# A change to a kernel

A Trainium2 kernel in raw Bass. Each change is traced through the code before it is run; then its result is given, and at the end why.

## The inputs

From the reference program:

~~~python
D_MODEL = 1024
BATCH = 1
SEQ = 512
DEPTH = 1
S5_GROUPS = 16
S5_GROUP_DIM = 16
S5_WIDTH = S5_GROUPS * S5_GROUP_DIM
S5_STATE = 64
S5_DT_MIN = 1e-3
S5_DT_MAX = 1e-1
MLSTM_HEADS = 4
MLSTM_HEAD_DIM = 96
MLSTM_WIDTH = MLSTM_HEADS * MLSTM_HEAD_DIM
MLSTM_CHUNK = 128
CONV_WIDTH = 4
FOX_HEADS = 6
FOX_HEAD_DIM = 64
FOX_WIDTH = FOX_HEADS * FOX_HEAD_DIM
FOX_BLOCK = 128
N_BRANCHES = 3
FFN_HIDDEN = -(-8 * D_MODEL // (3 * 256)) * 256
EPS = 1e-6
IN_SIZES = (S5_WIDTH,
            MLSTM_WIDTH,
            MLSTM_WIDTH,
            MLSTM_WIDTH,
            MLSTM_HEADS,
            MLSTM_HEADS,
            FOX_WIDTH,
            FOX_WIDTH,
            FOX_WIDTH,
            FOX_HEADS,
            N_BRANCHES * D_MODEL)
N_IN = S5_WIDTH + 3 * MLSTM_WIDTH + 2 * MLSTM_HEADS + 3 * FOX_WIDTH + FOX_HEADS + N_BRANCHES * D_MODEL
kernel_name = 'hybrid_s5_mlstm_fox_adaln'
~~~

The reference program's inputs, by name, type and shape:

~~~text
x: float32 [1, 512, 1024]
c: float32 [1, 1024]
mod_w: float32 [1, 1024, 6144]
mod_b: float32 [1, 6144]
norm1_g: float32 [1, 1024]
norm2_g: float32 [1, 1024]
w_in: float32 [1, 1024, 5646]
b_in: float32 [1, 5646]
s5_a_re: float32 [1, 16, 64]
s5_a_im: float32 [1, 16, 64]
s5_log_dt: float32 [1, 16]
s5_b_re: float32 [1, 16, 64, 16]
s5_b_im: float32 [1, 16, 64, 16]
s5_c_re: float32 [1, 16, 16, 64]
s5_c_im: float32 [1, 16, 16, 64]
s5_d: float32 [1, 256]
s5_w_glu: float32 [1, 256, 256]
mlstm_conv_w: float32 [1, 4, 384]
mlstm_conv_b: float32 [1, 384]
mlstm_wq: float32 [1, 4, 96, 96]
mlstm_wk: float32 [1, 4, 96, 96]
mlstm_norm_g: float32 [1, 384]
w_up_s5: float32 [1, 256, 1024]
w_up_mlstm: float32 [1, 384, 1024]
w_up_fox: float32 [1, 384, 1024]
w_out: float32 [1, 1024, 1024]
ffn_w1: float32 [1, 1024, 2816]
ffn_w3: float32 [1, 1024, 2816]
ffn_w2: float32 [1, 2816, 1024]
final_g: float32 [1024]
~~~

## The kernel

This version passes the check below. Parts that the changes do not touch are left out, as marked.

~~~python
import math
from contextlib import ExitStack
import concourse.bass as bass
from concourse import mybir
F32 = mybir.dt.float32
F32R = mybir.dt.float32r
I32 = mybir.dt.int32
ALU = mybir.AluOpType
ACT = mybir.ActivationFunctionType
AX = mybir.AxisListType
P = 128
D = 1024
KB = D // P
L = 512
# ... lines 15 to 18 left out
S5W, GD, NST = 256, 16, 64
NS5 = S5W // GD * NST // P
MH, MD = 4, 96
MW = MH * MD
FH, FD = 6, 64
# ... lines 24 to 38 left out
A_CHUNKS = ([("u", i) for i in range(2)] + [("mqk", i) for i in range(3)] + [("f", 0)]
# ... lines 40 to 58 left out
def build(nc, x, c, mod_w, mod_b, norm1_g, norm2_g, w_in, b_in, a_re, a_im, log_dt, b_re, b_im,
# ... lines 60 to 62 left out
    with es:
        base = (nc.sbuf_base + 127) // 128 * 128
        KiB = 1024
        def at(name, shape, dt, kib):
            return nc.alloc_sbuf_tensor_at(name, shape, dt, offset=base + int(kib * KiB))
        def sem(name):
            return es.enter_context(nc.semaphore(name))
# ... lines 70 to 79 left out
        ones = sm("ones", [P])
# ... lines 81 to 92 left out
        bq8 = sm("bq8", [3])
# ... lines 94 to 99 left out
        sel = sm("sel", [10], F32R)
# ... lines 101 to 104 left out
        emt = sm("emt", [NT, MH])
        mden = sm("mden", [2, NT])
        mrms = sm("mrms", [NT * MH])
        nmx = sm("nmx", [2])
        rsum = sm("rsum", [NT * FH])
        rinv = sm("rinv", [NT * FH])
# ... lines 111 to 133 left out
        pb = at("pb", [P, 2, L], F32, 111)
        xnT = at("xnT", [P, KB, L], F32, 99)
        hs = at("hs", [P, 2, L], F32, 121)
# ... lines 137 to 149 stand in the diff
        ctmp = at("ctmp", [P, L], F32, X + 11.5)
        tpos = at("tpos", [P, P], F32, X + 11.5)
        bT = at("bT", [P, 2, NS5, P], F32, X + 13.5)
        qr = at("qr", [MD, 2, L], F32, X + 13.5)
        kr = at("kr", [MD, 2, L], F32, X + 17.5)
        bpad = at("bpad", [P, 2, NS5, 4, 2, GD], F32, X + 21.5)
        pf = at("pf", [P, 2, L], F32, X + 21.5)
        pt = at("pt", [P, 2, L], F32, X + 25.5)
# ... lines 158 to 167 stand in the diff
        modB = at("modB", [P, 4, 2 * D], F32, Z)
        fcum = at("fcum", [10, L], F32, Z + 36.125)
        rows1 = at("rows1", [P, P], F32, Z + 36.125)
        rows2 = at("rows2", [P, P], F32, Z + 36.625)
        negm = at("negm", [MH, L], F32, Z + 38.125)
        bsrc = at("bsrc", [P, 2, NS5, GD], F32, Z + 38.125)
        bbar = at("bbar", [P, 2, NS5, GD], F32, Z + 39.125)
        nft = at("nft", [42, 2, L], F32R, Z + 40.125)
        negr = at("negr", [36, L], F32R, Z + 42.125)
        bx = at("bx", [P, 2, NS5, GD], F32, Z + 40.125)
        by = at("by", [P, 2, NS5, GD], F32, Z + 41.125)
        dy = at("dy", [P, 2, NS5, 32], F32, Z + 40.125)
        dx = at("dx", [P, 2, NS5, 32], F32, Z + 44.125)
        cdup = at("cdup", [P, 2, 2, 2, NST], F32, Z + 42.125)
        fo = at("fo", [P, FW], F32, Z + 44.125)
# ... lines 183 to 193 stand in the diff
                at("macc2", [P, D], F32, X + 21.5), at("macc3", [P, D], F32, 107)]
# ... lines 195 to 201 stand in the diff
        htm2 = at("htm2", [P, 4, L], F32, 131)
        whi4 = at("whi4", [P, 4, KB, P], F32R, 55)
        a_hi = at("a_hi", [P, NF, L], F32R, 71)
# ... lines 205 to 221 left out
        s_small = sem("small_weights_loaded")
# ... lines 223 to 247 left out
        s_xt = sem("x_transposed")
        s_xnc = sem("x_transposed_copied")
        s_hhi = sem("h_hi_ready")
# ... lines 251 to 256 stand in the diff
        s_tab = sem("s5_tables")
        s_bpad = sem("s5_b_placed")
# ... lines 259 to 285 left out
        s_cx = sem("conv_silu")
        s_vt = sem("v_transposed")
        s_vc = sem("v_copied")
        s_pad = sem("padding_zeroed")
        s_mqk = sem("mlstm_qk_product")
        s_mqkc = sem("mlstm_qk_copied")
        s_ms = sem("mlstm_scores")
        s_md = sem("mlstm_decay_arguments")
# ... lines 294 to 304 left out
        s_fs = sem("fox_scores")
# ... lines 306 to 370 left out
        PE_COLS = ((1280, 1792), (1792, 2048))
# ... lines 372 to 376 left out
        MQK_AT = [18 + 3 * h for h in range(MH)]
# ... lines 378 to 388 left out
        def _(sp_):
# ... lines 390 to 395 left out
            for k in range(KB):
                sp_.dma_start((modA, modB)[k // 4][:, k % 4], mod_w[k * P:(k + 1) * P, 0:2 * D]
                              ).then_inc(s_mod0[k], 16)
                if k == 1:
                    for src, n, r in ROWS1[5:]:
                        sp_.dma_start(rows1[r:r + n, :], src).then_inc(s_rows1, 16)
            for s in range(3):
                sp_.dma_start(raw[:, s], win_cols(*A_CHUNKS[s])).then_inc(w_loaded[s], 16)
            sp_.dma_start(bsrc[:, 0], b_re.rearrange("(i g) n p -> (g n) i p", g=2)).then_inc(s_s5w, 16)
            sp_.dma_start(bsrc[:, 1], b_im.rearrange("(i g) n p -> (g n) i p", g=2)).then_inc(s_s5w, 16)
            for q, src in enumerate((c_re, c_im)):
                for dup in range(2):
                    sp_.dma_start(cdup[:, q, :, dup, :], src.rearrange("(i g) p n -> (g p) i n", g=8)
                                  ).then_inc(s_s5w, 16)
            sp_.wait_ge(s_zero, 2)
            for c0, n, at0 in ((OFF_MF, MH, 0), (OFF_FF, FH, MH), (OFF_MI, MH, 32)):
# ... lines 412 to 418 stand in the diff
                    sp_.dma_start(wqk[p0:p1, 6 * q + e, :], src[h, d0:d0 + p1 - p0, :]).then_inc(s_small, 16)
            for s in range(4, NA):
                sp_.wait_ge(w_mm, s - 3)
                if s == S_F:
                    for c0, n, at0 in ((OFF_MF, MH, 0), (OFF_FF, FH, MH), (OFF_MI, MH, 32)):
# ... lines 424 to 426 left out
                else:
                    sp_.dma_start(raw[:, s % 4], win_cols(*A_CHUNKS[s])).then_inc(w_loaded[s % 4], 16)
                if s == 8:
                    sp_.wait_ge(s_evac, A_CHUNKS.index(("u", 1)) + 1)
                    for j in range(4):
# ... lines 432 to 437 stand in the diff
                        for b in range(4):
                            sp_.dma_start(y5[32 * b:32 * b + 32, :, j, :],
# ... lines 440 to 462 left out
            sp_.dma_start(gfin[:], final_g.rearrange("(a n) -> a n", a=1).broadcast_to([P, D])).then_inc(s_gf, 16)
# ... lines 464 to 486 left out
        def _(pool):
# ... lines 488 to 490 left out
            nc.gpsimd.memset(ones[:], 1.0).then_inc(s_const, 1)
# ... lines 492 to 498 left out
            nc.gpsimd.memset(wqk[:], 0.0).then_inc(s_pad, 1)
# ... lines 500 to 502 left out
            def link(ins):
                steps[0] += 1
                ins.then_inc(pool_step, 1)
                pool.wait_ge(pool_step, steps[0])
# ... lines 507 to 516 left out
            def decay():
# ... lines 518 to 520 left out
                ts(c_(PK), c_(PK), MAGIC, None, ALU.subtract)
# ... lines 522 to 535 left out
                T(c_(M4), c_(M4), c_(M4), ALU.mult).then_inc(s_mag, 1)
            pool.wait_ge(s_t3, 1)
            decay()
# ... lines 539 to 545 stand in the diff
                    dst = pm[:, PJ[j]:PJ[j] + P]
                    nc.gpsimd.affine_select(out=dst, in_=dst, compare_op=ALU.is_ge, fill=0.0, base=0,
                                            pattern=[[1, P]], channel_multiplier=-1).then_inc(s_mk, 1)
# ... lines 549 to 557 left out
            for k in H2_POOL:
                pool.wait_ge(s_hf, k + 1)
                T(h_lo[:, k], htm2[:, k % 4], h_hi[:, k].bitcast(F32), ALU.subtract).then_inc(s_hlop, 1)
# ... lines 561 to 569 left out
        def _(act):
            steps = [0]
            def link(ins):
                steps[0] += 1
                ins.then_inc(act_step, 1)
                act.wait_ge(act_step, steps[0])
# ... lines 576 to 579 left out
            act.dma_start(rows2[104:112, :].rearrange("i (j n) -> i j n", n=32),
                          s5_d.rearrange("(i n) -> i n", n=32).unsqueeze(1).broadcast_to([NS5, 4, 32])
                          ).then_inc(s_rows, 16)
            for src, n, r in ROWS1[:5]:
                act.dma_start(rows1[r:r + n, :], src).then_inc(s_rows1, 16)
# ... lines 585 to 592 left out
            A(rstd[:], ssq[:], ACT.Sqrt, bias=epst[:, 0:1], scale=1.0 / D).then_inc(s_std, 1)
            act.wait_ge(s_scal, 1)
            A(sp[:, SN], sp[:, TH], ACT.Sin).then_inc(s_trig, 1)
            A(sp[:, SH], sp[:, TH], ACT.Sin, scale=0.5).then_inc(s_trig, 1)
            def tables():
                act.wait_ge(s_ang, NS5)
                A(tab_s[:], tab_c[:], ACT.Sin, scale=TURN).then_inc(s_tab, 1)
                link(A(tab_c[:], tab_c[:], ACT.Abs))
                A(tab_c[:], tab_c[:], ACT.Sin, bias=halfpi[:, 0:1], scale=-TURN).then_inc(s_tab, 1)
            def hi(s):
# ... lines 603 to 605 left out
                if s == S_F:
                    A(w_high(s)[:, :, 0:10], raw[:, s % 4, :, 0:10], ACT.Copy)
                    A(w_high(s)[:, :, 32:36], raw[:, s % 4, :, 32:36], ACT.Copy).then_inc(w_hi, 1)
                else:
                    A(w_high(s), raw[:, s % 4], ACT.Copy).then_inc(w_hi, 1)
            def evac(s):
                kind, i = A_CHUNKS[s]
# ... lines 613 to 619 stand in the diff
                b = vec[:, vb:vb + 1]
                if kind == "u":
                    A(uj[:, i], src[:].rearrange("p (c j) -> p j c", j=4), ACT.Identity, bias=b).then_inc(s_evac, 1)
                elif kind in ("mqk", "fk"):
                    dst = {"mqk": mqk, "fk": kf}[kind]
                    A(dst[:, i], src[:], ACT.Identity, bias=b).then_inc(s_evac, 1)
                elif kind in ("mv", "fv"):
                    v = i + 3 * (kind == "fv")
                    if v >= 2:
                        act.wait_ge(s_vt, v - 1)
                    A(vtmp[:, v % 2], src[:], ACT.Identity, bias=b).then_inc(s_evac, 1)
                elif kind == "mo":
# ... lines 632 to 642 stand in the diff
                    if i == 12:
                        act.wait_ge(s_slabd, 4 * KB)
                    if i == 20:
# ... lines 646 to 648 left out
                    A(gates[:, i], src[:], ACT.Tanh, bias=hb[:, i:i + 1], scale=0.5).then_inc(s_evac, 1)
            def v_copy(v):
                act.wait_ge(s_vt, v + 1)
                src = ps[6][:].rearrange("p (t n) -> p t n", n=P)
                if v >= 3:
                    A(vf[:, :, (v - 3) * P:(v - 2) * P], src, ACT.Copy).then_inc(s_vc, 1)
                    return
                if v == 0:
                    act.wait_ge(s_mod1, 2)
                cuts = sorted({v * P, (v + 1) * P} | {m for m in range(0, MW, MD) if v * P < m < (v + 1) * P})
                for c0, c1 in zip(cuts, cuts[1:]):
# ... lines 660 to 665 stand in the diff
                if n >= 2:
                    act.wait_ge(s_fv, n - 1)
                A(pt[:, n % 2, 0:P * (t + 1)], ps[5][:, 0:P * (t + 1)], ACT.Copy).then_inc(s_fc, 1)
            def fox_exp(n):
                t, h = divmod(n, FH)
# ... lines 671 to 675 left out
                ln = P * (t + 1)
                A(pf[:, n % 2, 0:ln], ps[3 + n % 2][:, 0:ln], ACT.Exp, bias=nmx[:, n % 2:n % 2 + 1],
                  accum_out=rsum[:, n:n + 1]).then_inc(s_fe, 1)
            def fox_hi(t):
                act.wait_ge(s_foc, t + 1)
                A(yf_hi[:, :, t * P:(t + 1) * P], fox[:, :, t * P:(t + 1) * P], ACT.Copy).then_inc(s_yhi, 1)
            def row_copy(n):
                act.wait_ge(s_mrow, n + 1)
                ln = PE_COLS[n][1] - PE_COLS[n][0]
                A(modrow[:, n, 0:ln], ps[4 + n][0:1, 0:ln], ACT.Copy).then_inc(s_mrowc, 1)
            for k in range(KB):
                act.wait_ge(s_xt, k + 1)
                A(xnT[:, k], ps[k % 4][:], ACT.Copy).then_inc(s_xnc, 1)
# ... lines 689 to 692 left out
            for k in range(KB):
                act.wait_ge(s_modc, 2 + 2 * (k // 4))
                b, g = modc[:, k:k + 1], gs1[:, k:k + 1]
                if k % 2:
                    if k >= 3:
                        act.wait_ge(s_hlo, k - 1)
                    A(hs[:, 1], xnT[:, k], ACT.Identity, bias=b, scale=g).then_inc(s_hs, 1)
                A(h_hi[:, k], xnT[:, k], ACT.Identity, bias=b, scale=g).then_inc(s_hhi, 1)
            hi(2)
            hi(3)
            for t in range(1, S_F1):
# ... lines 704 to 711 left out
                if t == B_AT + 3:
                    act.wait_ge(s_bt, 4)
                    for g in range(4):
                        q, ut = divmod(g, 2)
                        A(bT[:, q, 4 * ut:4 * ut + 4, :].rearrange("p a b -> p (a b)"), ps[BT_BANK[g]][:],
                          ACT.Copy).then_inc(s_btc, 1)
                    blocks = bpad[:].rearrange("n q i j g p -> n (q i) j (g p)")
                    A(blocks[:, :, 0:3], blocks[:, :, 3:4].broadcast_to([P, 16, 3, 32]), ACT.Copy).then_inc(s_brep, 1)
                for ut in range(2):
                    if t == KM_AT[ut] + 3:
# ... lines 722 to 724 left out
                        for j in range(4):
                            ins = A(hkr[32 * j:32 * j + 32, 4 * ut:4 * ut + 4, 32 * j:P],
                                    lag[32 * j:32 * j + 32, :, 0:P - 32 * j], ACT.Copy)
                        ins.then_inc(s_kc, 1)
                if t == 16:
                    link(A(lf[:], fz[0:10, :], ACT.Abs))
                    link(A(lf[:], lf[:], ACT.Exp, scale=-1.0))
                    A(lf[:], lf[:], ACT.Ln, bias=1.0).then_inc(s_ln, 1)
# ... lines 733 to 735 left out
                if t in (10, 12, 14):
                    ci = (t - 10) // 2
                    act.wait_ge(s_conv, ci + 1)
                    if ci:
                        act.wait_ge(s_cx, ci)
                    A(ctmp[:], cx[:, ci], ACT.Tanh, scale=0.5).then_inc(s_convt, 1)
# ... lines 742 to 746 left out
                for h in range(MH):
                    a = MQK_AT[h]
                    if t == a + 3:
                        act.wait_ge(s_mqk, h + 1)
# ... lines 751 to 754 left out
                        A(qr[:, h % 2, :], ps[2][0:MD, :], ACT.Copy, scale=0.5).then_inc(s_mqkc, 1)
                        A(kr[:, h % 2, :], ps[5][0:MD, :], ACT.Copy, scale=0.5 * MD ** -0.5).then_inc(s_mqkc, 1)
# ... lines 757 to 761 left out
                for i in range(2):
                    if t == 33 + 2 * i:
                        act.wait_ge(s_glu, i + 1)
                        act.wait_ge(s_ymm, 2)
                        A(pb[:, i], ps[(2, 7)[i]][:], ACT.Tanh, scale=0.5).then_inc(s_glut, 1)
                if t == 36:
                    act.wait_ge(s_mvar, 1)
                    A(mrms[:], mrms[:], ACT.Sqrt, bias=epst[:, 0:1], scale=1.0 / MD).then_inc(s_mstd, 1)
                if t == 38:
                    act.wait_ge(s_y5, 2)
                    act.wait_ge(s_ms, NT * MH)
                    for i in range(2):
                        A(ys_hi[:, i].rearrange("p (c j) -> p j c", j=4), y5[:, i], ACT.Copy,
                          scale=0.5).then_inc(s_yhi, 1)
                if t == 42:
# ... lines 777 to 782 stand in the diff
                if 0 <= p < 12:
                    fox_exp(2 * p)
# ... lines 785 to 795 left out
                if 0 <= n < KB:
                    act.wait_ge(s_x2t, n + 1)
                    A(xT[:, n], ps[6][:], ACT.Copy).then_inc(s_x2c, 1)
                n = t - S_UP - 3
                if 0 <= n < KB:
                    for m in ([n - 1] if n else []) + ([n] if n == KB - 1 else []):
                        act.wait_ge(s_sum, 2 * (m + 1))
                        A(m_hi[:, m], mt[m % 2][:, 0], ACT.Copy, scale=0.5).then_inc(s_mhi, 1)
# ... lines 804 to 809 left out
            def scaled(n):
                A(x1g[:, n], xT[:, n], ACT.Copy, scale=gs2[:, n:n + 1]).then_inc(s_x1g, 1)
# ... lines 812 to 816 left out
            for n in range(S_F1 - 3 - S_OUT, KB):
                if n == KB - 1:
                    act.wait_ge(w_mm, S_F1 - 1)
                    for s in range(S_F1, S_F1 + 2):
                        act.wait_ge(w_loaded[s % 4], SLOT_LOADS[s])
                        A(whi4[:, s % 4], raw[:, s % 4], ACT.Copy).then_inc(w_hi, 1)
# ... lines 823 to 827 left out
            A(rstd[:], ps[5][:, 0:NT], ACT.Sqrt, bias=epst[:, 0:1], scale=1.0 / D).then_inc(s_std, 1)
            act.wait_ge(w_loaded[(S_F1 + 2) % 4], SLOT_LOADS[S_F1 + 2])
            A(whi4[:, (S_F1 + 2) % 4], raw[:, (S_F1 + 2) % 4], ACT.Copy).then_inc(w_hi, 1)
            for k in range(KB):
# ... lines 832 to 835 left out
                A(h_hi[:, k], htmp[:, k % 4], ACT.Identity, bias=b).then_inc(s_hf, 1)
# ... lines 837 to 839 left out
            A(whi4[:, s % 4], raw[:, s % 4], ACT.Copy).then_inc(w_hi, 1)
            def silu_pair(i, u):
# ... lines 842 to 845 left out
                A(a_hi[:, bass.ds(n, 1), :].rearrange("p a b -> p (a b)"), aa[:, u], ACT.Copy).then_inc(s_ahi, 1)
            with act.Fori(0, NF // 2 - 1) as i:
                for u in range(2):
                    silu_pair(i, u)
                    for w in range(2):
# ... lines 851 to 853 left out
                        A(whi4[:, s % 4], raw[:, s % 4], ACT.Copy).then_inc(w_hi, 1)
            def hi_w2(q):
# ... lines 856 to 859 left out
                A(whi4[:, s % 4, 0:nk], raw[:, s % 4, 0:nk], ACT.Copy).then_inc(w_hi, 1)
# ... lines 861 to 865 left out
            for n in (NF - 2, NF - 1):
# ... lines 867 to 870 left out
                A(a_hi[:, n], aa[:, u], ACT.Copy).then_inc(s_ahi, 1)
# ... lines 872 to 882 left out
            A(rstd[:], ps[6][:, 8:8 + NT], ACT.Sqrt, bias=epst[:, 0:1], scale=1.0 / D).then_inc(s_std, 1)
            for t in range(NT):
                act.wait_ge(s_std, 4)
                act.wait_ge(s_og, t + 1)
                A(otok[:, t, 0:512], otok[:, t, 0:512], ACT.Copy, scale=rstd[:, t:t + 1]).then_inc(s_oa, 1)
        @block.vector
        def _(dve):
            V = nc.vector
            steps = [0]
            def link(ins):
                steps[0] += 1
                ins.then_inc(dve_step, 1)
                dve.wait_ge(dve_step, steps[0])
# ... lines 896 to 911 left out
            def vectors():
# ... lines 913 to 916 left out
                V.tensor_scalar(bq8[:], vec[:, fq0:fq0 + 3], FD ** -0.5, None, ALU.mult).then_inc(s_halfb, 1)
# ... lines 918 to 1012 left out
            def c_masked():
                dve.wait_ge(s_ct, 1)
                dve.wait_ge(s_bpad, 4)
                for q in range(2):
                    V.tensor_tensor(dall[:, q, :, 0, :], ps[5][:, 256 * q:256 * q + 256].rearrange("n (i p) -> n i p", p=32),
                                    bmask[:, q].unsqueeze(1).broadcast_to([P, NS5, 32]), ALU.mult).then_inc(s_ctc, 1)
# ... lines 1019 to 1042 left out
            def lo(s):
                dve.wait_ge(w_hi, s + 1)
                if s == S_F:
                    V.tensor_tensor(wlo[:, s % 4, :, 0:10], raw[:, s % 4, :, 0:10],
                                    w_high(s)[:, :, 0:10].bitcast(F32), ALU.subtract)
                    V.tensor_tensor(wlo[:, s % 4, :, 32:36], raw[:, s % 4, :, 32:36],
                                    w_high(s)[:, :, 32:36].bitcast(F32), ALU.subtract).then_inc(w_lo, 1)
                else:
                    V.tensor_tensor(wlo[:, s % 4], raw[:, s % 4], w_high(s).bitcast(F32),
                                    ALU.subtract).then_inc(w_lo, 1)
# ... lines 1053 to 1067 left out
            for k in range(KB):
# ... lines 1069 to 1080 left out
                V.tensor_tensor(h_lo[:, k], hs[:, k % 2], h_hi[:, k].bitcast(F32), ALU.subtract).then_inc(s_hlo, 1)
            lo(2)
            lo(3)
            def s5_rotate(ut):
# ... lines 1085 to 1096 left out
                V.tensor_tensor(pp[:, 1], pp[:, 1], pq[:, 1], ALU.subtract).then_inc(s_rot, 1)
            def s5_scan(ut):
                dve.wait_ge(s_rot, ut + 1)
                for i in range(4):
                    decay = sp[:, M4, 4 * ut + i:4 * ut + i + 1].broadcast_to([P, P])
                    cols = slice(i * P, (i + 1) * P)
# ... lines 1103 to 1105 left out
            def s5_back(ut):
# ... lines 1107 to 1113 left out
                for q in range(2):
                    a, b = (w[:, q].rearrange("p (i c) -> p i c", c=P)[:, :, 0:P - 1] for w in (pp, pq))
                    ins = V.tensor_tensor(sst[:, q, 4 * ut:4 * ut + 4, 1:P], a, b, ALU.add if q else ALU.subtract)
# ... lines 1117 to 1123 left out
            def forget_rows():
                link(V.memset(rt[:], 0.0))
                dve.wait_ge(s_ln, 1)
                link(V.scalar_tensor_tensor(out=lf[:], in0=fz[0:10, :], scalar=0.0, in1=lf[:],
                                            op0=ALU.min, op1=ALU.subtract))
                link(V.tensor_tensor_scan(fcum[:], ones[0:10, 0:1].broadcast_to([10, L]), lf[:], 0.0,
                                          ALU.mult, ALU.add))
                link(V.tensor_copy(rt[0:MH, :], fz[32:36, :]))
                link(V.tensor_tensor(rt[0:MH, :], rt[0:MH, :], fcum[0:MH, :], ALU.subtract))
                link(V.tensor_tensor_scan(negm[:], rt[0:MH, :], rt[0:MH, :], 0.0, ALU.max, ALU.max))
                link(V.tensor_tensor(rt[32:36, :], negm[:], fcum[0:MH, :], ALU.add))
                link(V.tensor_scalar(rt[32:36, :], rt[32:36, :], -1.0, None, ALU.mult))
                V.tensor_scalar(negm[:], negm[:], -1.0, None, ALU.mult).then_inc(s_rt, 1)
            def m_rows():
                dve.wait_ge(s_rt, 1)
                link(V.tensor_scalar(negr[:], ones[0:36, 0:1].broadcast_to([36, L]), 0.0, None, ALU.mult))
                link(V.tensor_copy(negr[0:MH, :], negm[:]))
                link(V.tensor_tensor(negr[32:36, :], negm[:], negr[0:MH, :].bitcast(F32), ALU.subtract))
                link(V.tensor_scalar(sel[0:42, :], ones[0:42, 0:1].broadcast_to([42, 10]), 0.0, None, ALU.mult))
                link(V.tensor_copy(sel[0:10, :], ident[0:10, 0:10]))
                V.tensor_copy(sel[32:42, :], ident[32:42, 32:42]).then_inc(s_rows_m, 1)
            def conv(i):
                dve.wait_ge(s_evac, A_CHUNKS.index(("mqk", i)) + 1)
                def wc(tap):
                    return vec[:, V_CW + 3 * tap + i:V_CW + 3 * tap + i + 1]
# ... lines 1149 to 1157 left out
                        ins.then_inc(s_conv, 1)
            m_bank = {0: (3, 0), 1: (4, 0), 3: (4, 384), 2: (7, 0)}
            def m_args(h):
                dve.wait_ge(s_ms, NT * h + 1)
                if h:
                    dve.wait_ge(s_mnum, h)
                for j in range(NT):
                    V.tensor_scalar(pm[:, PJ[j]:PJ[j] + L - P * j], ps[6][:, P * j:L], gt[:, j, h:h + 1], 0.0,
                                    ALU.add, ALU.min).then_inc(s_md, 1)
            def m_weight(h):
                for j in range(NT):
                    dve.wait_ge(s_ms, NT * h + j + 1)
# ... lines 1170 to 1186 left out
            def m_variance():
                dve.wait_ge(s_mh, MH)
                link(V.tensor_tensor(msq[:], hall[:], hall[:], ALU.mult))
                V.tensor_reduce(mrms[:], msq[:].rearrange("p t (h n) -> p (t h) n", n=MD), AX.X,
# ... lines 1191 to 1195 left out
            def m_out(i):
                dve.wait_ge(s_mt, i + 1)
                V.scalar_tensor_tensor(out=hm[:, i], in0=mo[:, i], scalar=1.0, in1=ps[(2, 7, 2)[i]][:],
                                       op0=ALU.add, op1=ALU.mult).then_inc(s_hm, 1)
            def nft_row(t):
                if t >= 2:
                    dve.wait_ge(s_fs, FH * (t - 1))
                ln = P * (t + 1)
                if t == 0:
                    dve.wait_ge(s_ms, NT * MH)
                    link(V.tensor_scalar(nft[:], ones[0:42, 0:2].unsqueeze(2).broadcast_to([42, 2, L]), 0.0, None,
                                         ALU.mult))
                else:
                    dve.wait_ge(s_nft, t)
                v, n_hi = tmpp[0:10, 0:ln], nft[0:10, t % 2, 0:ln]
# ... lines 1211 to 1216 stand in the diff
                dve.wait_ge(s_fs, n + 1)
                if n >= 2:
                    dve.wait_ge(s_fe, n - 1)
                link(V.tensor_tensor(b[:, P * t:P * t + P], b[:, P * t:P * t + P], negmask[:], ALU.add))
                V.tensor_reduce(nmx[:, n % 2:n % 2 + 1], b[:, 0:P * (t + 1)], AX.X, ALU.max,
                                negate=True).then_inc(s_fm, 1)
            def fox_out(t):
                dve.wait_ge(s_fe, FH * (t + 1))
                link(V.reciprocal(rinv[:, FH * t:FH * t + FH], rsum[:, FH * t:FH * t + FH]))
                dve.wait_ge(s_fv, FH * (t + 1))
# ... lines 1227 to 1230 left out
                V.tensor_tensor(fo[:].rearrange("p (h n) -> p h n", n=FD),
                                ps[6][:, 0:FW].rearrange("p (h n) -> p h n", n=FD),
                                bcast(rinv[:, FH * t:FH * t + FH], FD), ALU.mult).then_inc(s_fo, 1)
            def fox_out_copy(t):
                dve.wait_ge(s_fot, t + 1)
                V.tensor_copy(fox[:, :, t * P:(t + 1) * P],
                              ps[5][:, 0:FW].rearrange("p (i n) -> p i n", n=P)).then_inc(s_foc, 1)
            def fox_lo(t):
                dve.wait_ge(s_yhi, 5 + t + 1)
                sl = slice(t * P, (t + 1) * P)
                V.tensor_tensor(yf_lo[:, :, sl], fox[:, :, sl], yf_hi[:, :, sl].bitcast(F32),
                                ALU.subtract).then_inc(s_ylo, 1)
            def merge_lo(n):
                dve.wait_ge(s_mhi, n + 1)
                V.scalar_tensor_tensor(out=m_lo[:, n], in0=mt[n % 2][:, 0], scalar=0.5,
                                       in1=m_hi[:, n].bitcast(F32), op0=ALU.mult,
                                       op1=ALU.subtract).then_inc(s_mlo, 1)
            def gated(n):
# ... lines 1249 to 1252 left out
                m0, banks = mt[n % 2], ((0, 1, 2), (3, 4, 7))[n % 2]
# ... lines 1254 to 1286 left out
            for t in range(1, S_F1):
# ... lines 1288 to 1340 left out
                if t in (11, 13, 15):
                    i = (t - 11) // 2
                    dve.wait_ge(s_convt, i + 1)
                    V.scalar_tensor_tensor(out=cx[:, i], in0=ctmp[:], scalar=1.0, in1=cx[:, i],
                                           op0=ALU.add, op1=ALU.mult).then_inc(s_cx, 1)
                for h in range(MH):
# ... lines 1347 to 1362 left out
                if t == 38:
                    for i in range(2):
                        dve.wait_ge(s_yhi, i + 1)
                        V.scalar_tensor_tensor(out=ys_lo[:, i].rearrange("p (c j) -> p j c", j=4), in0=y5[:, i],
                                               scalar=0.5,
                                               in1=ys_hi[:, i].bitcast(F32).rearrange("p (c j) -> p j c", j=4),
                                               op0=ALU.mult, op1=ALU.subtract).then_inc(s_ylo, 1)
# ... lines 1370 to 1374 left out
                if t == 42:
                    for i in range(3):
                        dve.wait_ge(s_yhi, 2 + i + 1)
# ... lines 1378 to 1383 stand in the diff
                if 0 <= p < 12:
                    fox_max(2 * p)
# ... lines 1386 to 1412 left out
            def lo4(s):
                dve.wait_ge(w_hi, s + 1)
                V.tensor_tensor(wlo[:, s % 4], raw[:, s % 4], whi4[:, s % 4].bitcast(F32),
                                ALU.subtract).then_inc(w_lo, 1)
# ... lines 1417 to 1422 left out
            def h2_lo(k):
                dve.wait_ge(s_hf, k + 1)
                V.scalar_tensor_tensor(out=h_lo[:, k], in0=htmp[:, k % 4], scalar=modc[:, 24 + k:25 + k],
                                       in1=h_hi[:, k].bitcast(F32), op0=ALU.add, op1=ALU.subtract
# ... lines 1427 to 1442 left out
            def act_product(n, u, dst):
# ... lines 1444 to 1448 left out
                V.tensor_tensor(dst(a_lo), aa[:, u], dst(a_hi).bitcast(F32), ALU.subtract).then_inc(s_alo, 1)
            with dve.Fori(0, NF // 2 - 1) as i:
                for u in range(2):
                    n = i * 2 + u
                    act_product(n, u, lambda a: a[:, bass.ds(n, 1), :].rearrange("p a b -> p (a b)"))
                    for w in range(2):
                        s = S_F1 + 4 + 2 * u + w
                        dve.wait_ge(w_hi, i * 4 + (s + 1))
                        V.tensor_tensor(wlo[:, s % 4], raw[:, s % 4], whi4[:, s % 4].bitcast(F32),
                                        ALU.subtract).then_inc(w_lo, 1)
            def lo_w2(q):
# ... lines 1460 to 1462 left out
                V.tensor_tensor(wlo[:, s % 4, 0:nk], raw[:, s % 4, 0:nk], whi4[:, s % 4, 0:nk].bitcast(F32),
                                ALU.subtract).then_inc(w_lo, 1)
# ... lines 1465 to 1490 left out
        def _(pe):
            mm = nc.tensor.matmul
# ... lines 1493 to 1567 left out
            def s5_in(ut):
# ... lines 1569 to 1571 left out
                for i in range(4 * ut, 4 * ut + 4):
                    for q in range(2):
                        ins = mm(ps[VIN_BANK[ut][q]][:, (i % 4) * P:(i % 4 + 1) * P], bT[:, q, i, :], u4[:, i],
                                 start=True, stop=True)
                ins.then_inc(s_vin, 1)
            def s5_lags(ut):
# ... lines 1578 to 1581 left out
                for i in range(4 * ut, 4 * ut + 4):
                    for q in range(2):
                        ins = mm(ps[5][:, (i % 4) * P:(i % 4 + 1) * P],
# ... lines 1585 to 1587 left out
            def s5_y(ut):
# ... lines 1589 to 1592 left out
                for i in range(4 * ut, 4 * ut + 4):
                    dst = ps[Y5_BANK[ut]][:, (i % 4) * P:(i % 4 + 1) * P]
                    for q in range(2):
                        mm(dst, dall[:, q, i, 1:5, :].rearrange("n k p -> n (k p)"), sst[:, q, i],
                           start=(q == 0), stop=False)
                    ins = mm(dst, hkr[:, i], u4[:, i], start=False, stop=True)
                ins.then_inc(s_ymm, 1)
            def v_transposes(v):
                pe.wait_ge(s_evac, A_CHUNKS.index(("mv", 0)) + v + 1)
                if v:
                    pe.wait_ge(s_vc, v)
                for t in range(NT):
                    ins = tr(ps[6][:, t * P:(t + 1) * P], vtmp[:, v % 2, t * P:(t + 1) * P], ident[:])
# ... lines 1606 to 1612 stand in the diff
                    pe.wait_ge(s_rot, 2)
                    pe.wait_ge(s_kc, 2)
                if h >= 2:
# ... lines 1616 to 1619 left out
                for q, bank in enumerate((2, 5)):
                    for n, (e, tile) in enumerate(parts):
                        ins = mm(ps[bank][0:MD, :], wqk[:, 6 * q + e, :], cx[:, tile], start=(n == 0),
                                 stop=(n == len(parts) - 1))
                ins.then_inc(s_mqk, 1)
            def m_scores(h):
# ... lines 1626 to 1633 left out
                mm(ps[6][:], sel[0:36, h:h + 1].broadcast_to([36, P]), negr[:], start=True, stop=True)
# ... lines 1635 to 1637 left out
                for j in range(NT):
                    b, c0 = {0: (3, 0), 1: (4, 0), 3: (4, 384), 2: (7, 0)}[j]
                    mm(ps[b][:, c0:c0 + L - P * j], kr[:, h % 2, j * P:(j + 1) * P], qr[:, h % 2, j * P:L],
                       start=True, stop=True).then_inc(s_ms, 1)
            def m_numerators(h):
                pe.wait_ge(s_mk, NT * (h + 1))
                pe.wait_ge(s_pad, 2)
                if h < MH - 1:
                    pe.wait_ge(s_mqkc, 2 * (h + 2))
                for t in range(NT):
                    for j in range(t + 1):
                        c0 = PJ[j] + P * (t - j)
                        ins = mm(ps[5][:, t * (MD + 1):(t + 1) * (MD + 1)], pm[:, c0:c0 + P], vm[:, j, h, :],
# ... lines 1651 to 1656 stand in the diff
                    pe.wait_ge(s_late, 2)
                else:
                    pe.wait_ge(s_mp, NT * MH)
                for k in range(2):
                    ins = mm(ps[(2, 7)[n]][:], wglu[:, k, n * P:(n + 1) * P],
# ... lines 1662 to 1672 left out
            def fox_scores(n):
                t, h = divmod(n, FH)
                ln = P * (t + 1)
                pe.wait_ge(s_nft, t + 1)
                if n >= 2:
# ... lines 1678 to 1689 stand in the diff
                if n:
                    pe.wait_ge(s_fc, n)
                else:
                    pe.wait_ge(s_mh, MH)
# ... lines 1694 to 1698 left out
            def fox_pv(n):
                t, h = divmod(n, FH)
# ... lines 1701 to 1703 left out
                for j in range(t + 1):
                    ins = mm(ps[6][:, FD * h:FD * h + FD], pt[:, n % 2, j * P:(j + 1) * P],
                             vf[:, j, FD * h:FD * h + FD], start=(j == 0), stop=(j == t))
# ... lines 1707 to 1721 left out
            def late_mod(g):
                pe.wait_ge(s_slabd, KB * (g + 1))
                pe.wait_ge(*((s_mqkc, 2 * 3), (s_mqkc, 2 * 4), (s_md, NT * MH), (s_hm, 2))[g])
                for i in range(KB):
                    ins = mm(ps[LATE_BANK[g]][:, i:i + 1], macc[g][:, i * P:(i + 1) * P], ones[:, 0:1],
# ... lines 1727 to 1791 left out
            for s in range(2, NA):
                pe.wait_ge(w_lo, s + 1)
                pe.wait_ge(s_evac, s - 1)
# ... lines 1795 to 1810 left out
            for n in range(KB):
# ... lines 1812 to 1814 left out
                if n == 0:
                    pe.wait_ge(s_evac, NA)
                    pe.wait_ge(s_hm, 3)
                elif n == 1:
                    pe.wait_ge(s_fe, NT * FH)
# ... lines 1820 to 1867 left out
            for k in range(KB):
                if k in H2_POOL:
                    pe.wait_ge(s_hlop, H2_POOL.index(k) + 1)
# ... lines 1871 to 1950 left out
~~~

## The check

Each version is built for the chip and then run in the instruction-level simulator with its race detector on. The run must end, and the outputs must be finite and agree with the reference within bounds. A version can fail by a data race, a semaphore race, a deadlock, NaN or inf, wrong values, a read of memory that it has not written, or a refusal by the build. The simulator fills memory that was never written with NaN and refuses most reads of bytes that still belong to an earlier tile.

## Change 1, to the kernel above

~~~diff
--- before.py
+++ after.py
@@ -137,13 +137,13 @@
         xtok = at("xtok", [P, NT, D], F32, 115)
         y5 = at("y5", [P, 2, 4, P], F32, 115)
         cx = at("cx", [P, 3, L], F32, 119)
-        hm = at("hm", [P, 3, L], F32, 119)
+        khi = [at("khi0", [P, 3, L], F32R, 119), at("khi1", [P, 3, L], F32R, 131)]
         mqk = at("mqk", [P, 3, L], F32, 125)
         hall = at("hall", [P, NT, MW], F32, 125)
         ym_hi = at("ym_hi", [P, 3, L], F32R, 125)
         X = 131
         wqk = at("wqk", [P, 12, MD], F32, X)
-        wglu = at("wglu", [P, 2, S5W], F32, X + 4.5)
+        wglu = at("wglu", [P, 2, S5W], F32, X + 11.5)
         pm = at("pm", [P, 1280], F32, X + 6.5)
         vtmp = at("vtmp", [P, 2, L], F32, X + 6.5)
         tmpa = at("tmpa", [P, 2, L], F32, X + 6.5)
@@ -158,10 +158,12 @@
         Z = X + 29.5
         vm = at("vm", [P, NT, MH, MD + 1], F32, Z)
         msq = at("msq", [P, NT, MW], F32, Z)
+        hm = at("hm", [P, 3, L], F32, Z)
         mo = at("mo", [P, 3, L], F32, Z + 6.125)
         vf = at("vf", [P, NT, FW], F32, Z + 12.125)
-        qpad = at("qpad", [P, FH, L], F32, Z + 18.125)
+        qst = at("qst", [P, FH, L], F32R, Z + 18.125)
         kf = at("kf", [P, 3, L], F32, Z + 30.125)
+        klo = at("klo", [P, 3, L], F32R, Z + 30.125)
         fz = at("fz", [36, L], F32, Z + 30.125)
         rt = at("rt", [36, L], F32, Z + 32.125)
         lf = at("lf", [10, L], F32, Z + 34.125)
@@ -183,11 +185,11 @@
         tmpp = at("tmpp", [P, L], F32, Z + 44.125)
         modrow = at("modrow", [1, 2, 512], F32, Z + 32.125)
         assert Z + 46.125 <= 207.5
-        fox = at("fox", [P, 3, L], F32, X)
-        ym_lo = at("ym_lo", [P, 3, L], F32R, X + 6)
+        fox = at("fox", [P, 3, L], F32, X + 6)
+        ym_lo = at("ym_lo", [P, 3, L], F32R, Z)
         ys_hi = at("ys_hi", [P, 2, L], F32R, X + 13.5)
         ys_lo = at("ys_lo", [P, 2, L], F32R, X + 17.5)
-        yf_hi = at("yf_hi", [P, 3, L], F32R, Z)
+        yf_hi = at("yf_hi", [P, 3, L], F32R, X)
         yf_lo = at("yf_lo", [P, 3, L], F32R, Z + 6)
         slab = at("slab", [P, 4, D], F32, 91)
         macc = [at("macc0", [P, D], F32, X + 21.5), at("macc1", [P, D], F32, X + 25.5),
@@ -195,7 +197,7 @@
         XT = Z + 12.125
         xtok2 = at("xtok2", [P, NT, D], F32, XT)
         xT = at("xT", [P, KB, L], F32, XT + 16)
-        mt = [at("mt0", [P, 3, L], F32, 115), at("mt1", [P, 3, L], F32, X)]
+        mt = [at("mt0", [P, 3, L], F32, 115), at("mt1", [P, 3, L], F32, X + 6)]
         sq = at("sq", [P, 2, L], F32, 115)
         sqa = at("sqa", [P, L], F32, 121)
         htmp = at("htmp", [P, 4, L], F32, 123)
@@ -251,6 +253,11 @@
         s_hs = sem("h_in_float32")
         s_hlo = sem("h_lo_ready")
         s_evac = sem("w_in_chunk_out")
+        s_wglu = sem("w_glu_loaded")
+        s_qhi = sem("fox_q_hi")
+        s_qlo = sem("fox_q_lo")
+        s_khi = sem("fox_k_hi")
+        s_klo = sem("fox_k_lo")
         s_scal = sem("s5_scalar_inputs")
         s_trig = sem("s5_trig")
         s_ang = sem("s5_angles")
@@ -412,7 +419,6 @@
                 sp_.dma_start(fbias[at0:at0 + n, :], b_in[c0:c0 + n].rearrange("(n a) -> n a", a=1)
                               ).then_inc(s_small, 16)
             sp_.dma_start(raw[:, 3], win_cols(*A_CHUNKS[3])).then_inc(w_loaded[3], 16)
-            sp_.dma_start(wglu[:], w_glu.rearrange("(k p) n -> p k n", p=P)).then_inc(s_small, 16)
             sp_.wait_ge(s_pad, 1)
             for q, src in enumerate((wq, wk)):
                 for e, (h, _, p0, p1, d0) in enumerate(HEAD_PARTS):
@@ -432,6 +438,9 @@
                         for b in range(4):
                             sp_.dma_start(u4[32 * j:32 * j + 32, b::4, :],
                                           uj[32 * b:32 * b + 32, :, j, :]).then_inc(s_u4, 16)
+                if s == 22:
+                    sp_.wait_ge(s_cx, 3)
+                    sp_.dma_start(wglu[:], w_glu.rearrange("(k p) n -> p k n", p=P)).then_inc(s_wglu, 16)
                 if s == 25:
                     sp_.wait_ge(s_gelu, 2)
                     for j in range(4):
@@ -539,7 +548,6 @@
             pool.wait_ge(s_mod1, 2)
             pool.wait_ge(s_hlo, KB)
             nc.gpsimd.memset(vm[:, :, :, MD], 1.0).then_inc(s_pad, 1)
-            nc.gpsimd.memset(qpad[:], 0.0).then_inc(s_pad, 1)
             for h in range(MH):
                 for j in range(NT):
                     pool.wait_ge(s_mp, NT * h + j + 1)
@@ -613,7 +621,7 @@
                 src = ps[s % 2]
                 act.wait_ge(w_mm, s + 1)
                 if kind == "f":
-                    act.wait_ge(s_small, 16 * 16)
+                    act.wait_ge(s_small, 16 * 15)
                     A(fz[:], src[0:36, :], ACT.Identity, bias=fbias[0:36, 0:1]).then_inc(s_evac, 1)
                     return
                 vb = V_BIN + VB[kind] + i
@@ -632,11 +640,14 @@
                     act.wait_ge(s_halfb, 4)
                     A(mo[:, i], src[:], ACT.Tanh, bias=hb[:, 24 + i:25 + i], scale=0.5).then_inc(s_evac, 1)
                 elif kind == "fq":
-                    act.wait_ge(s_pad, 3)
-                    A(qpad[0:FD, 2 * i, :], src[0:FD, :], ACT.Identity, bias=bq8[0:FD, i:i + 1],
-                      scale=FD ** -0.5)
-                    A(qpad[FD:P, 2 * i + 1, :], src[FD:P, :], ACT.Identity,
-                      bias=bq8[FD:P, i:i + 1], scale=FD ** -0.5).then_inc(s_evac, 1)
+                    act.wait_ge(s_vt, 6)
+                    if i == 2:
+                        act.wait_ge(s_qlo, 1)
+                    q = vtmp[:, i % 2]
+                    A(q, src[:], ACT.Identity, bias=bq8[:, i:i + 1], scale=FD ** -0.5).then_inc(s_evac, 1)
+                    act.wait_ge(s_evac, s + 1)
+                    A(qst[0:FD, 2 * i], q[0:FD], ACT.Copy)
+                    A(qst[FD:P, 2 * i + 1], q[FD:P], ACT.Copy).then_inc(s_qhi, 1)
                 else:
                     if i == 0:
                         act.wait_ge(s_ymm, 2)
@@ -660,6 +671,14 @@
                     h, d0 = divmod(c0, MD)
                     ins = A(vm[:, :, h, d0:d0 + c1 - c0], src[:, :, c0 - v * P:c1 - v * P], ACT.Copy)
                 ins.then_inc(s_vc, 1)
+            def fox_k_hi(i):
+                act.wait_ge(s_mqk, MH)
+                act.wait_ge(s_evac, A_CHUNKS.index(("fk", i)) + 1)
+                even, odd = (khi[h // 3][:, h % 3] for h in (2 * i, 2 * i + 1))
+                A(even[0:FD], kf[0:FD, i], ACT.Copy)
+                A(odd[FD:P], kf[FD:P, i], ACT.Copy)
+                A(even[FD:P], kf[0:FD, i], ACT.Copy)
+                A(odd[0:FD], kf[FD:P, i], ACT.Copy).then_inc(s_khi, 1)
             def fox_copy(n):
                 t, h = divmod(n, FH)
                 act.wait_ge(s_ft, n + 1)
@@ -777,6 +796,8 @@
                     act.wait_ge(s_hm, 3)
                     for i in range(3):
                         A(ym_hi[:, i], hm[:, i], ACT.Identity, scale=ngh[:, i:i + 1]).then_inc(s_yhi, 1)
+                if 30 <= t < 33:
+                    fox_k_hi(t - 30)
                 p = t - FOX_AT - 3
                 if 0 <= p - 2 < 12:
                     fox_copy(2 * (p - 2) + 1)
@@ -1211,6 +1232,17 @@
                 link(V.tensor_scalar(v, fcum[:, 0:ln], fcum[:, P * t:P * t + 1], -1.0, ALU.subtract, ALU.mult))
                 link(V.tensor_copy(n_hi, v))
                 V.tensor_tensor(nft[32:42, t % 2, 0:ln], v, n_hi.bitcast(F32), ALU.subtract).then_inc(s_nft, 1)
+            def fox_q_lo(i):
+                dve.wait_ge(s_qhi, i + 1)
+                q = vtmp[:, i % 2]
+                V.tensor_tensor(qst[FD:P, 2 * i], q[0:FD], qst[0:FD, 2 * i].bitcast(F32), ALU.subtract)
+                V.tensor_tensor(qst[0:FD, 2 * i + 1], q[FD:P], qst[FD:P, 2 * i + 1].bitcast(F32),
+                                ALU.subtract).then_inc(s_qlo, 1)
+            def fox_k_lo(i):
+                dve.wait_ge(s_khi, i + 1)
+                even, odd = (khi[h // 3][:, h % 3] for h in (2 * i, 2 * i + 1))
+                V.tensor_tensor(klo[0:FD, i], kf[0:FD, i], even[0:FD].bitcast(F32), ALU.subtract)
+                V.tensor_tensor(klo[FD:P, i], kf[FD:P, i], odd[FD:P].bitcast(F32), ALU.subtract).then_inc(s_klo, 1)
             def fox_max(n):
                 t, h = divmod(n, FH)
                 b = ps[3 + n % 2]
@@ -1378,6 +1410,10 @@
                         V.scalar_tensor_tensor(out=ym_lo[:, i], in0=hm[:, i], scalar=ngh[:, i:i + 1],
                                                in1=ym_hi[:, i].bitcast(F32), op0=ALU.mult,
                                                op1=ALU.subtract).then_inc(s_ylo, 1)
+                if 19 <= t < 22:
+                    fox_q_lo(t - 19)
+                if 30 <= t < 33:
+                    fox_k_lo(t - 30)
                 if t in (32, 34, 36):
                     nft_row((t - 32) // 2)
                 p = t - FOX_AT - 3
@@ -1606,7 +1642,7 @@
                 ins.then_inc(s_vt, 1)
             def m_qk(h):
                 pe.wait_ge(s_cx, 3)
-                pe.wait_ge(s_small, 16 * 16)
+                pe.wait_ge(s_small, 16 * 15)
                 if h:
                     pe.wait_ge(s_mqkc, 2 * h)
                 else:
@@ -1651,6 +1687,7 @@
                                  start=(j == 0), stop=(j == t))
                 ins.then_inc(s_mnum, 1)
             def glu(n):
+                pe.wait_ge(s_wglu, 16)
                 pe.wait_ge(s_y5l, 16 * 16)
                 if n == 0:
                     pe.wait_ge(s_mqkc, 2 * MH)
@@ -1678,12 +1715,15 @@
                     pe.wait_ge(s_fe, n - 1)
                 else:
                     pe.wait_ge(s_mp, NT * MH)
-                    pe.wait_ge(s_evac, A_CHUNKS.index(("fk", 2)) + 1)
+                    pe.wait_ge(s_qlo, 3)
+                if t == 0:
+                    pe.wait_ge(s_klo, h // 2 + 1)
                 b = ps[3 + n % 2][:, 0:ln]
                 mm(b, sel[0:42, MH + h:MH + h + 1].broadcast_to([42, P]), nft[:, t % 2, 0:ln],
                    start=True, stop=False)
-                mm(b, qpad[:, h, t * P:(t + 1) * P], kf[:, h // 2, 0:ln], start=False,
-                   stop=True).then_inc(s_fs, 1)
+                own, q = slice(FD * (h % 2), FD * (h % 2) + FD), qst[:, h, t * P:(t + 1) * P]
+                mm(b, q, khi[h // 3][:, h % 3, 0:ln], start=False, stop=False)
+                mm(b, q[own], klo[own, h // 2, 0:ln], start=False, stop=True).then_inc(s_fs, 1)
             def fox_transposes(n, outs):
                 t, h = divmod(n, FH)
                 pe.wait_ge(s_fe, n + 1)
~~~

### Trace

**1. The diff in order.**
- `hm` moves from 119 to Z. `khi0` takes 119..125 and `khi1` takes 131..137 (KiB; X=131, Z=160.5).
- `wglu` moves from X+4.5 to X+11.5, or 142.5..144.5.
- `qpad` becomes `qst` (F32R, same bytes). `klo` aliases `kf`.
- `fox` goes to X+6 (137..143), `ym_lo` to Z, `yf_hi` to X (131..137), `mt1` to X+6.
- Five semaphores are added: `s_wglu`, `s_qhi`, `s_qlo`, `s_khi`, `s_klo`.
- SP: the `wglu` load moves to s==22. Pool: the `qpad` memset goes.
- ACT: `s_small` becomes 16*15, the fq evacuation is rewritten, and `fox_k_hi` runs at t=30..32.
- DVE: `fox_q_lo` runs at t=19..21 and `fox_k_lo` at t=30..32.
- PE: `m_qk` waits 16*15, `glu` waits `s_wglu`, and `fox_scores` uses three matmuls.

**2. Semaphore counts.** The old `s_small` total of 16 was three `fbias` loads, one `wglu` load and twelve `wqk` loads. Without `wglu` it is 15, and both printed waits say 16*15. `s_wglu` gets one DMA of 16 and is waited at 16. `s_pad` is now `wqk` (1) and `vm` (2). `m_numerators` waits for 2, and the wait for 3 went with its block. `s_qhi`, `s_qlo`, `s_khi` and `s_klo` each reach 3, with one producing engine each. No count disagrees.

**3. Is `wglu` safe at 142.5..144.5?** `ctmp` and `tpos` share those bytes. `ctmp` is last read by the DVE product that increments `s_cx`. The load follows `sp_.wait_ge(s_cx, 3)`, reached at t=15, so SP at s=22 does not stall a producer it depends on. `pm` ends at 142.5 and `bT` begins at 144.5. `glu` waits for the load. `fox` reaches 143 and overlaps the first 0.5 KiB, but its writer `fox_out_copy` waits on `s_fot`, raised by PE work. The old `fox` overlapped the old `wglu` in the same sense. The new overlap needs `glu` to precede the first fox output transpose on PE. The tanh of `s_glu` at t=33 and t=35, ahead of any tile's output, indicates it does.

**4. The fq evacuation.** For i=0 ACT waits `s_vt` 6, so all six readers of `vtmp` are done, then writes slot 0. It waits on its own `s_evac` increment before reading `q` back, which covers the same-engine read after write. i=1 uses slot 1. i=2 reuses slot 0 and waits `s_qlo` 1, which means DVE has finished reading slot 0; ACT's own earlier reads are covered by the same wait, since `fox_q_lo(0)` waits `s_qhi` 1, which ACT raises on the last of them.

Can this stall? `fox_q_lo(0)` is at DVE t=19 and needs `s_qhi` 1 from i=0, which ACT issues earlier. The chunk positions are left out, so the exact trip is unseen.

**5. `vtmp` against `pm` and `tmpa`.** `vtmp` is 137.5..141.5, inside `pm`. `m_args(0)` needs scores after the copy at t=18+3=21, and the last `fox_q_lo` is at t=21 on the same DVE. `fox_q_lo(2)` waits `s_qhi` 3, which follows ACT's reads. The call trip of `m_args` is left out. `tmpa` has the same bytes and no printed use, so nothing printed shows a clash.

**6. Are `qst` bytes all written?** For head 2i, ACT writes the high part in 0:64 and DVE writes the remainder in 64:128. For head 2i+1 the halves swap. All 128 partitions are covered, so the removed zero memset leaves no hole. The earlier owner `modB` is retired before: `v_copy(0)` waits `s_mod1` 2 on ACT, ahead of these writes.

**7. `khi` and `klo`.** `khi0` lies on `cx` and `khi1` on `wqk`. Both are last read by `m_qk`, and `act.wait_ge(s_mqk, MH)` closes that. `m_qk(3)` is at 27 and needs the t=27 copies, so t=30 is reachable. Both halves of each head's `khi` are filled from that head's half of `kf`. `klo` overwrites `kf` elementwise in place after `s_khi`, which follows all four ACT reads. `fz` and `rt` in those bytes precede the fk evacuation, as before.

**8. Operand legality.** The DVE subtractions have both inputs starting at partition 0 or both at 64, so the Trainium skill's two-quadrant hang does not apply. The outputs of `fox_q_lo` shift to the other half, as existing code does with 32:36 from 0:4. All matmul operands are F32R. The last matmul for odd heads uses K=64 from partition 64, a legal row tile.

The skill warns that different row tiles must not write one bank together. Here the K=42 and K=64 matmuls into a bank have a full K=128 matmul between them, and the next score uses the other bank.

**9. Arithmetic.** The stacked product gives q_hi·k_hi + q_lo·k_hi, and `q[own]` with `klo[own]` gives q_hi·k_lo. The start and stop flags are true/false, false/false, false/true, one group per bank. The result is at least as precise as a split product needs.

**10. Waits in `fox_scores`.** n=0 and n=1 wait `s_qlo` 3. At t=0 the heads 0..5 wait `s_klo` 1,1,2,2,3,3. Each `s_klo` implies the matching `khi`. Later tiles inherit it on PE.

**11. `hm` and `ym_lo` at Z.** `vm` is last read by the numerators, and `msq` by DVE's own reduction. `m_out` waits `s_mt`, which follows both. `ym_lo[:, i]` overwrites `hm[:, i]` in place after `s_yhi` 2+i+1, so ACT's read is finished. `mo` starts at Z+6.125, clear of `hm`.

**12. `yf_hi` on `khi1`.** Both are exactly 131..137. `fox_hi(t)` waits only `s_foc` t+1, while the scores of every tile with h>=3 read `khi1`. If `fox_hi(0)` ran before the last scores, it would overwrite keys.

If all `fox_hi` calls follow `fox_exp(23)` on ACT, then `s_fs` 24 covers them. The `s_yhi` numbering (`5 + t + 1`) puts them after t==42, late in the fox loop. The call lines are left out, so this stays open. The consistent moves of `fox` off `khi1` and `mt1` off `yf_hi` fit late calls.

**13. `mt0`, 115..121, over `khi0`.** `gated(0)` consumes PE output products that are issued after all scores on PE. The exact wait lines are left out.

**14. Weighing.** Counts, coverage, arithmetic and most lifetimes close. The riskiest new access is the ACT write of `yf_hi` over `khi1`. It would be a data race if interleaved, and it is closed by `fox_exp`'s wait for the last score preceding it on ACT. The forecast is a narrow pass, with a data race as the alternative.

Verdict before the run: it passes the check (chance of passing: 56 in 100).

### Result

The version failed with a data race.

~~~text
RaceCondition: Single-core race (core 0)
WRITE(pm_117) without proper synchronization with prior op READ(vtmp_118) which is DVE instruction #293, but this WRITE is only synchronized with DVE instructions through #292.
Prior Instruction I-2227 : DVE TensorTensor wait:S[fox_q_hi]>=3 out=[dt.float32r@qst_133_set+198656:[[3072, 64], [1, 512]]] in=[dt.float32@vtmp_118_set:[[1024, 64], [1, 512]], dt.float32@qst_133_set+2048:[[3072, 64], [1, 512]]] op=AluOpType.subtract 
Current Instruction I-2234 : DVE TensorScalarPtr wait:S[mlstm_scores]>=1 out=[dt.float32@pm_117_set:[[1280, 128], [1, 512]]] in=[dt.float32@bank6_set:[[512, 128], [1, 512]], dt.float32@gt_75_set:[[144, 128], [1, 1]], 0] op0=AluOpType.add reverse0=False op1=AluOpType.min reverse1=False apply_transpose=False is_tensor_scalar_addr=False is_scalar_tensor_tensor=False is_tensor_tensor_scan=False negate_second_output=False  update:S[mlstm_decay_arguments]++1
~~~

## Trying a fix

The prior read is the first subtraction of `fox_q_lo(2)`: `s_qhi` at 3, `vtmp` slot 0, partitions 0:64, `qst` offset 198656 = 64*3072 + 4*512, head 4. The current write is `m_args(0)` with j=0: `s_ms` at 1, 512 columns of `pm`. Both start at 137.5. The queue issues the write later, but DVE is synchronized only through #292, short of the read, #293. Issue order alone does not order the two accesses. The change began reading `vtmp` on DVE for q. A repair can make DVE await both subtractions of `fox_q_lo(2)`; the second carries the third `s_qlo` increment. The wait belongs in `m_args(0)`, the first writer of `pm`. Later heads inherit it. The in-place `klo` and `ym_lo` writes show no such slip.

~~~diff
--- before.py
+++ after.py
@@ -1183,4 +1183,6 @@
                 if h:
                     dve.wait_ge(s_mnum, h)
+                else:
+                    dve.wait_ge(s_qlo, 3)
                 for j in range(NT):
                     V.tensor_scalar(pm[:, PJ[j]:PJ[j] + L - P * j], ps[6][:, P * j:L], gt[:, j, h:h + 1], 0.0,
~~~

`s_qlo` reaches 3 only when the last q remainder is done, so all DVE reads of `vtmp` precede the first `pm` write. The message places those subtractions earlier in the DVE queue, so the wait should not deadlock. No count or address changes. The main remaining risk is `yf_hi` over `khi1`: `fox_hi` call lines are left out, and an early call would race with later scores. The matching moves of `fox` and `mt1` favour a pass. Chance of passing: 76 in 100.

The patched version failed with a data race.

~~~text
PsumBankConflict: PSUM bank conflict (core 0): PE WRITE(bank4) and the earlier PE WRITE(bank4) both use PSUM bank 4, partitions 0-31, and nothing orders them: the earlier instruction is PE instruction #1031 and engine PE is only synchronized with PE instructions through #1001. PSUM collision: two Tensor Engine matmuls from different row tiles (stationary operands at SBUF partitions 0 and 64, tiling mode 64x128) write the same PSUM bank quadrant (partitions 0-127 and 0-127) without ordering. The PE array runs different row tiles of one tiling mode concurrently; on trn2 this is NRT error 1004 (PSUM_COLLISION) at 4 or more fp32 columns per matmul and silently wrong sums at 1-2 columns. Order the two with a semaphore wait, or put them on different banks. (neuron-cc's scheduler fences such pairs, in a pass concourse does not run; Tile serializes the accesses to each PSUM bank.)
[cut]
~~~

### A second try, on top of the first

The first fault is gone; the run shows another that it hid. Step 8 named this pair and dismissed it. In `fox_scores` for an odd head, the `sel[0:42]` matmul has K=42 from partition 0 and the `klo` matmul has K=64 from partition 64. Both write bank 4, since n and h share parity. The message gives stationary operands at 0 and 64 in mode 64x128; the earlier write is #1031, while PE is synchronized only through #1001. The K=128 matmul between them carries no semaphore, so it orders nothing for the check. A PE self-wait before the `klo` matmul would order the two. An increment on the middle matmul covers both earlier ones. It keeps the operands and the sum; `s_fs` cannot serve, since it announces the finished score. Even heads stay on row tile 0.

~~~diff
--- before.py
+++ after.py
@@ -259,4 +259,5 @@
         s_khi = sem("fox_k_hi")
         s_klo = sem("fox_k_lo")
+        s_fpart = sem("fox_score_partial")
         s_scal = sem("s5_scalar_inputs")
         s_trig = sem("s5_trig")
@@ -1725,5 +1726,6 @@
                    start=True, stop=False)
                 own, q = slice(FD * (h % 2), FD * (h % 2) + FD), qst[:, h, t * P:(t + 1) * P]
-                mm(b, q, khi[h // 3][:, h % 3, 0:ln], start=False, stop=False)
+                mm(b, q, khi[h // 3][:, h % 3, 0:ln], start=False, stop=False).then_inc(s_fpart, 1)
+                pe.wait_ge(s_fpart, n + 1)
                 mm(b, q[own], klo[own, h // 2, 0:ln], start=False, stop=True).then_inc(s_fs, 1)
             def fox_transposes(n, outs):
~~~

Each score adds one to `s_fpart` and PE waits for n+1, so the K=42 write is complete before the other row tile starts. Only earlier PE work is awaited, so no deadlock follows. Reuse of the bank by score n+2 is already ordered through `s_fe`. One semaphore is added, and the scores are likely issued in order of n. The chief remaining risk is still `yf_hi` over `khi1`, whose `fox_hi` calls are left out. Chance of passing: 80 in 100.

The patched version passed the check.

The run confirms that both faults are gone for the check; the patched version was not run on a chip. The run of the first patch had tested the first wait alone. The second wait adds more order than needed: even heads write bank 3 from row tile 0 only, so `if h % 2` before the wait would do. The first patch's "main remaining risk", `yf_hi` over `khi1`, rested on left-out lines and did not appear.

## Why change 1 failed

First fault. The rule comes from the message: queue order on DVE does not count as completion of the earlier read. No printed wait of `m_args(0)` led to `s_qlo`. Before the change the printed reader of `vtmp` was PE's transpose.

Chip harm from it is not settled and not run. The Trainium skill calls VectorE's queue strict FIFO and reports stale same-engine read-after-write that one intervening DVE op removes. That measurement is of a read after a write; here a write follows a read, and the second subtraction stands between them. Harm looks unlikely.

Second fault. Two matmuls from different row tiles of one tiling mode need a wait or an explicit drain between them before they write one bank quadrant, and a full-array matmul between them is neither for the check. Before the change the second operand was `qpad[:, h]` over all 128 partitions, so a score had no matmul starting at partition 64. Whether a chip would collide with the full-array matmul in between was not run and is not settled.

The trace in hindsight. Step 5 went wrong. It found the right pair of buffers, then closed with "the last `fox_q_lo` is at t=21 on the same DVE" and "nothing printed shows a clash". It assumed that a later place on the same queue orders the write after the read. The printed waits of `m_args` could be read against that, and the kernel's own `link` helper waits on DVE's own increments.

The version before the change passed the check, so PE's read was ordered before the `pm` write; the PE call lines that would show how, presumably through `s_ms`, are left out. The change made DVE a reader without a wait to match.

Step 8 went wrong too. It quoted the right rule on row tiles, then let the K=128 matmul in between stand for an ordering. The first fault hid this one until it was mended.

Step 14 consequently ranked `yf_hi` over `khi1` as the riskiest access. The patched version keeps those addresses and shows no race there.

To carry over. When a buffer gains a reader on a new engine, list every later write to the bytes that share its address and find a wait on that reader's own increment or on that of a later compute instruction of its engine, directly or through a chain of waits, or an explicit drain of that engine that the write is ordered after, even when the writer is on the same engine. Likewise, when a matmul group gains a slice that starts at another row tile, find a semaphore wait or an explicit drain between it and the earlier matmuls that write the same bank quadrant from a different row tile of the same tiling mode, or give them different banks. For the check, a full-array matmul that merely stands between them is not a wait.
